# A change to a kernel

A Trainium2 kernel in Tile. Each change is traced through the code before it is run; then its result is given, and at the end why.

## The inputs

From the reference program:

~~~python
D_MODEL = 2048
BATCH = 1
SEQ = 512
DEPTH = 1
MEM_LEN = 256
ROPE_THETA = 500000.0
EPS = 1e-6
Q_BLOCK = 128
NEG = -1e30
NSA_HEADS = 16
NSA_KV_HEADS = 4
NSA_HPG = NSA_HEADS // NSA_KV_HEADS
NSA_DK = 96
NSA_DV = 64
NSA_ROT = NSA_DK // 4
CMP_BLOCK = 32
CMP_STRIDE = 16
SEL_BLOCK = 64
SEL_TOPK = 16
WINDOW = 512
MLA_HEADS = 16
MLA_NOPE = 64
MLA_ROPE = 32
MLA_DV = 64
MLA_Q_RANK = 512
MLA_KV_RANK = 256
XA_HEADS = 4
XA_DIM = 128
D_FF = 4 * D_MODEL
SPLITS = (NSA_HEADS * NSA_DK,
          NSA_KV_HEADS * NSA_DK, NSA_KV_HEADS * NSA_DV,
          NSA_KV_HEADS * NSA_DK, NSA_KV_HEADS * NSA_DV,
          NSA_KV_HEADS * NSA_DK, NSA_KV_HEADS * NSA_DV,
          NSA_HEADS * 3,
          MLA_Q_RANK, MLA_KV_RANK, MLA_ROPE,
          D_MODEL, D_MODEL)
D_IN = (NSA_HEADS * NSA_DK + 3 * NSA_KV_HEADS * (NSA_DK + NSA_DV) + NSA_HEADS * 3
        + MLA_Q_RANK + MLA_KV_RANK + MLA_ROPE + 2 * D_MODEL)
kernel_name = 'hybrid_nsa_mla_gated_block'
~~~

The reference program's inputs, by name, type and shape:

~~~text
x: float32 [1, 512, 2048]
mem: float32 [1, 256, 2048]
g_mix: float32 [1, 2048]
w_in: float32 [1, 2048, 8400]
cmp_pos_k: float32 [1, 32, 96]
cmp_w1_k: float32 [1, 3072, 96]
cmp_w2_k: float32 [1, 96, 96]
cmp_pos_v: float32 [1, 32, 64]
cmp_w1_v: float32 [1, 2048, 64]
cmp_w2_v: float32 [1, 64, 64]
mla_g_q: float32 [1, 512]
mla_w_uq: float32 [1, 512, 1536]
mla_g_kv: float32 [1, 256]
mla_w_uk: float32 [1, 256, 1024]
mla_w_uv: float32 [1, 256, 1024]
w_o_nsa: float32 [1, 1024, 2048]
w_o_mla: float32 [1, 1024, 2048]
w_out: float32 [1, 2048, 2048]
g_xattn: float32 [1, 2048]
g_mem: float32 [1, 2048]
xa_wq: float32 [1, 2048, 512]
xa_wkv: float32 [1, 2048, 1024]
xa_wo: float32 [1, 512, 2048]
g_mlp: float32 [1, 2048]
w_ff1: float32 [1, 2048, 8192]
w_ff2: float32 [1, 8192, 2048]
g_final: float32 [2048]
~~~

## The kernel

This version passes the check below. Parts that the changes do not touch are left out, as marked.

~~~python
from collections import deque
from contextlib import ExitStack
import numpy as np
import concourse.bass as bass
import concourse.tile as tile
from concourse import mybir
F32 = mybir.dt.float32
F32R = mybir.dt.float32r
AF = mybir.ActivationFunctionType
OP = mybir.AluOpType
S, D, DFF, MEM = 512, 2048, 8192, 256
KT = D // 128
# ... lines 13 to 18 left out
SC_XA = 128 ** -0.5
N_SLOTS, N_PAIRS, PAIR = 40, 5, 2112
O_KC, O_VC, O_KS, O_VS, O_KW, O_VW, O_G, O_CQ, O_GA, O_GB = (
    1536, 1920, 2176, 2560, 2816, 3200, 3456, 3504, 4304, 6352)
LAG, LEAD = 2, 0.22
# ... lines 24 to 30 stand in the diff
    (("q", 0), ("q", 1), ("q", 2), ("vc", 2), ("vc", 3), ("g", 0)),
    (("ks", 0), ("kw", 0), ("q", 3), ("q", 4), ("vs", 0), ("vw", 0)),
    (("ks", 1), ("kw", 1), ("q", 5), ("q", 6), ("vs", 1), ("vw", 1)),
    (("q", 7), ("q", 8), ("q", 9), ("q", 10), ("q", 11)),
    (("ks", 2), ("kw", 2), ("q", 12), ("q", 13), ("vs", 2), ("vw", 2)),
    (("ks", 3), ("kw", 3), ("q", 14), ("q", 15), ("vs", 3), ("vw", 3)))
# ... lines 37 to 60 left out
G_MIX, G_XA, G_MEM, G_MLP, G_Q, G_KV, G_N = 0, 16, 32, 48, 64, 68, 70
M_PK, M_PV, M_W2K, M_W2V, M_N = 0, 32, 64, 160, 224
O_PART = {"q": 0, "kc": O_KC, "vc": O_VC, "ks": O_KS, "vs": O_VS, "kw": O_KW, "vw": O_VW, "g": O_G}
def part_cols(nm):
    return 48 if nm == "g" else 64 if nm[0] == "v" else 96
def _col(v):
    return np.ascontiguousarray(v.reshape(-1, 128).T)
def _units(a):
    u = {}
    w = a["w_in"][0].reshape(KT, 128, -1)
# ... lines 71 to 143 left out
class HL:
    def __init__(self, hi, lo):
        self.hi, self.lo = hi, lo
        self.hr, self.lr = hi.bitcast(F32R), lo.bitcast(F32R)
    def __getitem__(self, k):
        o = HL.__new__(HL)
        o.hi, o.lo, o.hr, o.lr = self.hi[k], self.lo[k], self.hr[k], self.lr[k]
        return o
class Slots:
# ... lines 153 to 155 left out
        self.free, self.of, self.low = deque(range(n)), {}, n
        self.lent, self.out = deque(), {}
        self.puts, self.since = 0, deque([0] * n)
        self.newer = False
    def get(self):
        return self.take(max(0, len(self.free) - KEEP) if self.newer else 0)
# ... lines 162 to 168 left out
    def add(self, pool, n):
        m = self.size
        self.more, self.size = pool, m + n
        self.free.extend(range(m, m + n))
        self.since.extend([self.puts] * n)
    def plain(self):
        if not self.lent or len(self.free) > KEEP and self.since[0] < self.lent[0][1]:
            return self.take(0)
        t = self.lent.popleft()[0]
        self.out[id(t)] = t
        return t
    def put(self, t):
        self.puts += 1
        if id(t) in self.out:
            self.lent.append((self.out.pop(id(t)), self.puts))
        else:
            self.free.append(self.of.pop(id(t))[0])
            self.since.append(self.puts)
    def lend(self, *areas):
        self.puts += 1
        self.lent.extend((t, self.puts) for t in areas)
BLOCKS = ((0, 0), (0, 1), (1, 1), (1, 1), (0, 1), (1, 0), (1, 0))
def dram(tag):
    if tag[0] != "wo":
        return tag
    _, n, c, i = tag
    return "wo", c, *BLOCKS[n], i
class Stream:
    RAW, HLB, LOOK = 2, 3, 4
    def __init__(self, k, dram_w, order, info, first_load=False):
        self.k, self.dram, self.order, self.info = k, dram_w, order, info
        self.first_load = first_load
        self.raw = [k.slots.get() for _ in range(self.RAW)]
        self.hl = [(k.slots.get(), k.slots.get()) for _ in range(self.HLB)]
        self.n = self.nd = self.ns = self.nl = self.nr = self.warm = 0
        self.late = deque()
        self.log = []
        self.last = len([t for t in order if t[0] not in ("gt", "f1", "f2")]) if order else 0
        self.at, self.user, self.sums = {}, {}, {}
    def src(self, tag):
        off, c = self.info[dram(tag)]
        return bass.AP(tensor=self.dram.tensor, offset=self.dram.offset + off, ap=[[c, 128], [1, c]])
# ... lines 211 to 227 left out
    def done(self, t):
# ... lines 229 to 289 left out
    def trim(self):
        self._low(0)
        i = (self.n - 1) % self.HLB
        for t in [*self.raw, *(t for j, h in enumerate(self.hl) if j != i for t in h)]:
            self.k.slots.put(t)
        self.raw, self.hl = [], [self.hl[i]]
# ... lines 296 to 299 left out
    def get(self, tag):
        n = self.n
        self.n += 1
        if self.order is None:
            self.log.append(tag)
            return HL(*self.hl[0])
        assert self.order[n] == tag, (self.order[n], tag)
        self._split(2 * (n + self.HLB) - 1)
        while self.nl < 2 * n + 2:
            self._low(len(self.late) - 1)
        c = self.info[dram(tag)][1]
        h, l = self.hl[n % self.HLB]
        return HL(h[:, :c], l[:, :c])
# ... lines 313 to 316 left out
def drain(g):
    for _ in g:
        pass
class Side:
# ... lines 321 to 323 left out
        self.post = None
        self.pace = 1.0
        self.acc = self.pacc = 0.0
    def add(self, g):
        self.q.append(g)
    def step(self):
# ... lines 330 to 337 left out
    def end_post(self):
        while self.post is not None:
            self.starved = False
            self.step_post()
            if self.starved and not self.step():
                raise RuntimeError("no area is free")
# ... lines 344 to 355 left out
    def drain(self):
        self.end_post()
        while self.step():
            pass
        self.k.settle()
        self.acc = 0
class Layer:
    def __init__(self, tc, ctx, a, order, info):
# ... lines 364 to 379 left out
        self.d_nsa = dr.tile([8, 128, 512], F32, name="d_nsa")
# ... lines 381 to 385 left out
        self.slots = Slots(sp, "s", N_SLOTS, 1024)
        self.pairs = Slots(sp, "d", N_PAIRS - 2, PAIR)
# ... lines 388 to 390 left out
        self.W = Stream(self, a["wts"], self.parts[0], info, True)
        self.bg = None
        cp = self.cp
        self.gains = cp.tile([128, G_N], F32, name="gains")
# ... lines 395 to 399 left out
        self.ident, self.ones = c[:, C_ID:C_ID + 128], c[:, C_ONE:C_ONE + 1]
        self.PP = cp.tile([128, 2560], F32, name="PP")
        self.P = [self.PP[:, 1280 * i:1280 * i + 1280] for i in range(2)]
        self.pi = self.pti = 0
# ... lines 404 to 409 stand in the diff
        t.matmul(ps, a.hr, b.lr, start=False, stop=False)
        t.matmul(ps, a.lr, b.hr, start=False, stop=last)
    def mm_x(self, ps, a, b, first, last):
        t = self.nc.tensor
        t.matmul(ps, a.hr, b.hr, start=first, stop=False)
        t.matmul(ps, a.lr, b.hr, start=False, stop=False)
        t.matmul(ps, a.hr, b.lr, start=False, stop=last)
    def split(self, o, src, scale=None):
        nc = self.nc
        if scale is None:
            nc.scalar.copy(o.hr, src)
            nc.vector.tensor_sub(o.lr, src, o.hi)
        else:
            nc.scalar.activation(o.hr, src, AF.Copy, scale=scale)
            nc.vector.scalar_tensor_tensor(o.lr, src, scale, o.hi, op0=OP.mult, op1=OP.subtract)
# ... lines 425 to 428 left out
    def later(self, kind, runs, f):
        self.lows.append([self.n_mm if kind == "mm" else self.n_st, runs, f, kind])
    def split_late(self, o, src, scale=None, runs=0, kind="st"):
        nc = self.nc
        if scale is None:
            nc.scalar.copy(o.hr, src)
            low = lambda: nc.vector.tensor_sub(o.lr, src, o.hi)
        else:
            nc.scalar.activation(o.hr, src, AF.Copy, scale=scale)
            low = lambda: nc.vector.scalar_tensor_tensor(o.lr, src, scale, o.hi, op0=OP.mult, op1=OP.subtract)
# ... lines 439 to 441 left out
        for _, _, f, _ in now:
# ... lines 443 to 447 left out
    def new_st(self):
        self.n_st += 1
        self.settle(lambda e: e[3] == "st" and e[0] <= self.n_st - 3)
        return self.psst.tile([128, 512], F32, name="st")
# ... lines 452 to 454 left out
    def slot_hl(self, rows=128, n=512):
        t = self.slots.get()
        h = HL(t[:rows, :n], t[:rows, 512:512 + n])
        h.slot = t
        return h
    def put(self, *hs):
        for h in hs:
            t = h.slot if isinstance(h, HL) else h
            (self.pairs if id(t) in self.pairs.of else self.slots).put(t)
    def halves(self, n):
        sl = [self.slots.get() for _ in range((n + 1) // 2)]
        return [sl[i // 2][:, (i % 2) * 512:(i % 2) * 512 + 512] for i in range(n)], sl
# ... lines 467 to 481 left out
        ps = self.new_st()
# ... lines 483 to 487 left out
        ps = self.new_st()
# ... lines 489 to 492 left out
    def sumsq(self, src, k, sq, acc):
        nc = self.nc
        if k == 0:
            nc.scalar.activation(acc, src, AF.Square)
        else:
            nc.scalar.activation(sq, src, AF.Square)
            nc.gpsimd.tensor_add(acc, acc, sq)
# ... lines 500 to 513 left out
    def heads_T(self, n, take):
        for v in range(n):
            while not self.slots.free:
                self.side.starved = True
                yield
            ps = self.new_st()
            for tt in range(4):
                self.nc.tensor.transpose(ps[:96, tt * 128:tt * 128 + 128], self.Rv(tt, 512)[:, v * 96:v * 96 + 96],
                                         self.ident)
            h = self.slot_hl(96)
            self.split_late(h, ps[:96, :], runs=2)
            take(h)
            yield
        self.settle()
    def chunk(self, name, c, ncols, evac, rate, nk=16, per=2, xs=None, on_k=None):
        xs = xs or self.X
        ps = [self.new_mm()[:, :ncols] for _ in range(4)]
# ... lines 531 to 550 left out
    def ft(self, name, f, xs, rate=0.0, n=512, on_k=None, turn=0):
        ps = self.new_mm()[:, :n]
# ... lines 553 to 570 left out
    def scores(self, item):
# ... lines 572 to 593 left out
        def step(i):
# ... lines 595 to 634 left out
    def values(self, item):
# ... lines 636 to 639 left out
        n_groups, st = len(groups), {}
# ... lines 641 to 660 left out
        def pv(n):
            if item["first"] and n == 0:
                self.O = self.new_o()
            for kt in groups[n]:
# ... lines 665 to 668 left out
                if mem:
                    self.mm(o, v, h, first, last)
                    continue
                nc.tensor.matmul(o, v, h.hr, start=first, stop=last and kt == 4, skip_group_check=True)
                if kt < 4:
                    nc.tensor.matmul(o, v, h.lr, start=False, stop=last, skip_group_check=True)
            if item["last"] and n == n_groups - 1:
                item["fin"](self.O)
        def step(n):
# ... lines 678 to 681 left out
        return [lambda n=n: step(n) for n in range(n_groups + LAG)]
    def attend(self, items, start=None):
        if start:
            start()
        for it in items:
            a = self.scores(it)
            b = self.values(self.prev) if self.prev else []
            done = self.prev and self.prev.get("done")
            self.prev = it
            for f in merge(a, b, LEAD):
                self.settle(lambda e: e[1] <= 0 or e[3] == "x")
                f()
                yield
            if it.get("read"):
                it["read"]()
            if done:
                done()
    def flush(self):
        for f in self.values(self.prev):
            self.settle(lambda e: e[1] <= 0 or e[3] == "x")
            f()
            yield
        if self.prev.get("done"):
            self.prev["done"]()
        self.prev = None
    def out_pair(self, h, dram):
        def fin(O):
            nc = self.nc
            p = slice(64 * (h % 2), 64 * (h % 2) + 64)
            s = self.ost[:, :]
            nc.scalar.copy(s[p, :], O[0:64, :])
            def rest():
# ... lines 714 to 719 stand in the diff
        nc, a = self.nc, self.a
        self.X = [self.slot_hl() for _ in range(KT)]
        self.xraw, self.xslots = self.halves(8)
        self.x0 = self.slots.get()
        nc.sync.dma_start(self.x0[:, :129], a["x0"][:, :129])
        self.xd = 1
        self.W.prime(0)
        nc.scalar.dma_start(self.gains, a["gains"])
# ... lines 728 to 730 left out
        nc.scalar.activation(first, first, AF.Copy, scale=first[:, 0:1])
        self.xload(1)
        self.W.prime(1)
# ... lines 734 to 742 left out
        z, ps = z.bitcast(F32R), self.new_st()
        for _ in range(8):
            self.nc.tensor.matmul(ps, z[:, :128], z, start=True, stop=True)
        self.put(t)
    def new_acc(self):
        s = self.acc_slot = self.slots.get()
        self.acc, self.macc = s[:, :512], s[:, 512:768]
# ... lines 750 to 752 left out
    def xload(self, upto):
        while self.xd <= upto and self.xd < KT:
            self.nc.sync.dma_start(self.xraw[self.xd % 6], self.a["xT"][self.xd])
            self.xd += 1
    def xsplit(self, k):
        self.split(self.X[k], self.xraw[k % 6], self.gains[:, G_MIX + k:G_MIX + k + 1])
    def x0split(self, o):
        self.split(self.X[0][:, o], self.x0[:, 1:513][:, o], self.x0[:, :1])
    def xprep(self, k):
        for j in (1,) if k == 0 else (2,) if k == 1 else (3, 4) if k == 2 else (k + 2,):
            if j < KT:
                self.xsplit(j)
        self.sumsq(self.xraw[k % 6] if k else self.x0[:, 1:513], k, self.xraw[6 + k % 2], self.acc)
# ... lines 766 to 768 left out
    def proj(self):
# ... lines 770 to 794 left out
        for c, parts in enumerate(CHUNKS):
# ... lines 796 to 801 left out
            self.chunk("P", c, n, evac, 0 if c < 2 else T["r0"] if c == 2 else T["r1"],
                       on_k=on_k0 if c == 0 else on_k1 if c == 1 else None)
# ... lines 804 to 810 left out
    def proj_post(self, c):
# ... lines 812 to 818 left out
        if g is not None:
# ... lines 820 to 822 left out
            kp, vs = self.pairs.get(), self.slots.get()
# ... lines 824 to 862 left out
        if c in READY:
            h0, h1 = READY[c]
            g = h0 // 4
            def start():
# ... lines 867 to 870 left out
                ks, c = self.grp[g][1], self.kcc[:, g * 32:g * 32 + 32]
# ... lines 872 to 887 left out
        ps = self.new_st()
# ... lines 889 to 897 left out
    def compress(self):
# ... lines 899 to 913 left out
        def fetch():
            if not pieces:
                return
            nm, d, p0 = pieces.popleft()
            n = 8 * d
            w1, rw = a["w1" + nm][:, p0 * d:p0 * d + n], self.slots.get()
            nc.sync.dma_start(rw[:d, :n], w1)
            if nm == "v":
                nc.sync.dma_start(rw[64:, :n], w1)
            raws.append((nm, d, p0, rw))
        def split():
            if not raws:
                return
            nm, d, p0, rw = raws.popleft()
            n = 8 * d
            wh = self.slots.get()
            if nm == "k":
                wl = self.slots.get()
                w = HL(wh[:, :n], wl[:, :n])
                nc.scalar.copy(w.hr[:d], rw[:d, :n])
                nc.vector.tensor_sub(w.lr[:d], rw[:d, :n], w.hi[:d])
                ready.append((p0, w, [wh, wl]))
            else:
                w = wh.rearrange("p (t e) -> p t e", t=8)
                r3, wr = rw[:, :n].rearrange("p (t e) -> p t e", t=8), w.bitcast(F32R)
                nc.scalar.copy(wr[:, :, :64], r3)
                nc.vector.tensor_sub(wr[:, :, 64:], r3, w[:, :, :64])
                ready.append((p0, wr, [wh]))
            self.put(rw)
        fetch()
        fetch()
        for _ in range(3):
# ... lines 946 to 991 left out
    def cmp_taps(self, nm, p0, w, acc):
# ... lines 993 to 995 left out
        for i in range(8):
            late, q = divmod(p0 + i, 16)
# ... lines 998 to 1000 left out
            if nm == "k":
# ... lines 1002 to 1005 left out
                yield
            else:
                mm(acc[:, o], w[:, i, :], self.vc2.bitcast(F32R)[:, run], first)
                if i % 2:
                    yield
    def nsa_items(self, g, heads):
        kp, ks, kw, vs, _ = self.grp[g]
        vr, vcr = vs.bitcast(F32R), self.vcc.bitcast(F32R)
        its = []
        for h in heads:
            gate = [lambda i, c=3 * h + b: self.G[:, i, c:c + 1] for b in range(3)]
            q, last = self.q[h], h % 4 == 3
            its.append({"q": q, "k": ks, "gate": gate[1], "cgate": self.G[:, :, 3 * h], "first": True, "last": False,
                        "both": self.grp[g][4],
                        "v": lambda kt: vcr[:, g, :] if kt == 4 else vr[:, kt * 128:kt * 128 + 128]})
            its.append({"q": q, "k": kw, "gate": gate[2], "first": False, "last": True,
                        "fin": self.out_pair(h, self.d_nsa),
# ... lines 1023 to 1025 left out
            if last:
                its[-1]["done"] = lambda: self.put(vs, *([self.nsa_slot] if g == 3 else []))
        return its
    def proj_m(self, rate):
# ... lines 1030 to 1032 left out
        self.cq, self.ckv, self.cpairs = [], [], []
        def evac(c):
            def f(tt, ps):
                nc.scalar.activation(self.Rv(tt, NC_M[c]), ps, AF.Copy, scale=self.rx[:, tt:tt + 1])
            return f
        def post(c):
            for tt in range(4):
                r = self.Rv(tt, 512)
                sq = self.gst
                n = 384 if c == 0 else 128
                nc.scalar.activation(sq[:, :n], r[:, :n], AF.Square, accum_out=self.ssq[:, 4 * c + tt:4 * c + tt + 1])
                if c:
                    nc.scalar.activation(sq[:, 128:384], r[:, 128:384], AF.Square, accum_out=self.ssk[:, tt:tt + 1])
                    self.rope(r[:, 384:416].rearrange("p (n d) -> p n d", n=1), 1, 0, ROT_B, C_CB, C_SB, tt)
                    nc.gpsimd.tensor_copy(r[:, 416:448], r[:, 384:416])
                yield
            for j in range(3):
                ps = self.new_st()
                for tt in range(4):
# ... lines 1052 to 1060 stand in the diff
                yield
            self.settle()
            if c:
                nc.vector.tensor_add(self.ssq[:, :4], self.ssq[:, :4], self.ssq[:, 4:8])
                nc.vector.tensor_scalar(self.ssq[:, 4:8], self.ssk, 2.0, None, op0=OP.mult)
        ml = self.mem_load()
# ... lines 1067 to 1075 stand in the diff
        self.put(self.X[-1])
        drain(ml)
    def mla_q(self, q, rate):
        nc = self.nc
        out = []
        def evac(tt, ps):
            nc.scalar.activation(self.Rv(tt, 384), ps, AF.Copy, scale=self.rq[:, tt:tt + 1])
        def post():
            for tt in range(4):
                self.rope(self.Rv(tt, 384).rearrange("p (n d) -> p n d", n=4), 4, DV, ROT_B, C_CB, C_SB, tt)
                yield
            yield from self.heads_T(4, out.append)
# ... lines 1088 to 1094 stand in the diff
        vv = vs[:, :2048].rearrange("p (h k d) -> p h k d", h=4, k=4)
        def evac(tt, ps):
            sc = self.rkv[:, tt:tt + 1]
            r = self.Rv(tt, 384).rearrange("p (n d) -> p n d", n=4)
            p = ps.rearrange("p (w n d) -> p w n d", w=2, n=4)
            nc.scalar.activation(r[:, :, :64], p[:, 0], AF.Copy, scale=sc)
            nc.gpsimd.tensor_copy(r[:, :, 64:], self.Rv(tt, 512)[:, None, 416:448].to_broadcast([128, 4, 32]))
            hi, lo = vv[:, :, tt, :64], vv[:, :, tt, 64:]
# ... lines 1103 to 1110 stand in the diff
        for j in range(4):
            its.append({"q": qs[j], "k": ks[j], "first": True, "last": True,
                        "fin": self.out_pair(4 * q + j, self.d_mla),
                        "v": lambda kt, o=512 * j: vr[:, o + kt * 128:o + kt * 128 + 128],
                        "read": lambda j=j: self.put(qs[j], ks[j])})
        its[-1]["done"] = lambda: self.put(vs)
        return its
    def wn(self, c, rate, on_k=None):
        nc = self.nc
        st, sl = self.halves(4)
        def evac(tt, ps):
            nc.scalar.copy(st[tt], ps)
            nc.scalar.dma_start(self.d_n[tt][:, 512 * c:512 * c + 512], st[tt])
# ... lines 1124 to 1192 stand in the diff
            self.nc.sync.dma_start(self.gl[c][tt].rearrange("p (s n) -> p s n", s=2),
                                   self.d_g[tt].rearrange("p (s n) -> p s n", s=2)[:, :, 512 * c:512 * c + 512])
    def mixed(self, c):
        g = self.gl.pop(c)
        for f in range(4):
# ... lines 1198 to 1201 left out
            yield
        self.put(*g)
    def mix(self):
        v = self.nc.vector
        self.rp = [self.pairs.get() for _ in range(4)]
        self.RES = [self.rp[d // 4][:, d % 4 * 512:d % 4 * 512 + 512] for d in range(KT)]
        self.S, self.rows = {}, []
        self.gated(0)
        for c in range(4):
            if c < 3:
                self.gated(c + 1)
            def evac(tt, ps, g=self.gl[c]):
                x = g[tt][:, 512:]
                v.scalar_tensor_tensor(x, x, 1.0, ps, op0=OP.add, op1=OP.mult)
                v.tensor_add(g[tt][:, :512], g[tt][:, :512], x)
            def on_k(k):
                if c > 1 and k == 7:
                    self.s_low(0, c - 2)
                elif c > 1 and k == 6:
                    self.s_high(0, c - 2)
                if c > 1 and k % 2:
                    t = self.slots.get()
                    d = 2 * len(self.rows)
                    self.rows.append(t)
                    for e in range(2):
                        self.nc.sync.dma_start(t[:, 512 * e:512 * e + 512], self.a["xT"][d + e])
            self.chunk("wm", c, 512, evac, 0, nk=8, xs=self.M, on_k=on_k)
            self.side.post = self.mixed(c)
# ... lines 1230 to 1232 left out
    def s_sum(self, n, i):
# ... lines 1234 to 1236 left out
        if n == 1 and i == 0:
            self.mp = self.pairs.get()
# ... lines 1239 to 1260 left out
    def w_out(self):
        nc, v = self.nc, self.nc.vector
        banks = [[self.new_mm() for _ in range(4)], None]
        self.acc, sq = self.PP[:, 2048:], [self.PP[:, 512 * i:512 * i + 512] for i in range(2)]
# ... lines 1265 to 1283 left out
        for n in range(7):
# ... lines 1285 to 1289 left out
            elif n == 6:
                self.put(self.rp[2], self.rp[3])
            for c in range(4):
                ps = banks[which][c]
                for i in range(2):
                    w = self.W.get(("wo", n, c, i))
                    S = self.S.get((n, i))
                    for kk in range(4):
# ... lines 1298 to 1301 left out
                        if kk == 1:
                            self.W.mid()
                            if n == 0 and c == 1:
                                for _ in range(2):
                                    self.side.step_post()
                                if i:
                                    self.side.end_post()
# ... lines 1309 to 1321 left out
            for i in range(2):
                self.put(self.S[n, i].hi, self.S[n, i].lo)
        while ready:
# ... lines 1325 to 1327 left out
    def mm7(self, ps, a, b, first, last):
        m = self.nc.tensor.matmul
        m(ps, a.hr, b.hr, start=first, stop=False, skip_group_check=True)
        m(ps, a.hr, b.lr, start=False, stop=False, skip_group_check=True)
# ... lines 1332 to 1357 stand in the diff
            if k == 0:
                ps = self.new_st()
                for t in range(2):
                    nc.tensor.matmul(ps[:, t:t + 1], self.macc[:, t * 128:t * 128 + 128], self.ones,
                                     start=True, stop=True)
                nc.vector.tensor_scalar(self.ssq[:, 8:], ps[:, :2], 0.25, None, op0=OP.mult)
        ps = self.ft("mk", h, self.MX, rate, n=256, on_k=on1 if h == 1 else None)
        self.later("mm", 1, lambda: nc.scalar.copy(self.kf[:, h * 256:h * 256 + 256], ps))
    def mem_v(self, rate):
        nc = self.nc
        ps = [self.new_mm() for _ in range(2)]
        for u in range(8):
            w = self.W.get(("mv", u, 0))
            for kk in range(2):
                k = 2 * u + kk
                for i in range(2):
                    self.mm(ps[i], self.MX[k][:, i * 128:i * 128 + 128], w[:, kk * 512:kk * 512 + 512], k == 0, k == 15)
                    self.side.run(rate, i == 1)
                if kk == 0:
                    self.W.mid()
        for i in range(2):
            nc.scalar.copy(self.vf[:, i * 512:i * 512 + 512], ps[i])
    def mem_scale(self):
        nc = self.nc
        t = self.slots.get()
        rbm = t[:, :256]
        self.bcast(self.rm, rbm, 2)
        k = self.kf.rearrange("p (h m) -> p h m", h=4)
        nc.vector.tensor_mul(k, k, rbm[:, None, :].to_broadcast([128, 4, 256]))
        for i in range(2):
            v = self.vf[:, i * 512:i * 512 + 512]
            nc.scalar.activation(v, v, AF.Copy, scale=self.rm[:, i:i + 1])
        self.put(t)
    def cross(self, rate):
        nc = self.nc
        self.pt = [self.slot_hl() for _ in range(LAG + 1)]
        tmp, sl = self.halves(2)
        self.oX = [self.slot_hl() for _ in range(4)]
        ks, vs = ((self.slots.get(), self.slots.get()) for _ in range(2))
        K, V = HL(*ks), HL(*vs)
        raw, qs = [], []
        def query(h):
            t = tmp[h % 2]
            nc.vector.tensor_mul(t, raw[h], self.rbc)
            q = self.slot_hl()
            self.split(q, t)
# ... lines 1404 to 1410 left out
        def on_k(h, k):
            if h == 0 and k == 0:
                self.split(K, self.kf)
                self.split(V, self.vf)
            elif h == 0 and k == 15:
                self.rx2 = self.col_stats(self.acc, "rx2")
            elif h == 1 and k == 5:
                self.bcast(self.rx2, self.rbc)
                query(0)
            elif h == 1 and k == 9 or h > 1 and k == 4:
                attention(h - 1)
# ... lines 1422 to 1426 left out
        for _ in range(N_PAIRS):
# ... lines 1428 to 1432 left out
        for f in range(4):
            ps = [self.new_mm() for _ in range(4)]
            for h in range(2):
                w = self.W.get(("xo", f, h))
                for kk in range(2):
                    k = 2 * h + kk
                    if f == 0 and k == 3:
                        self.side.drain()
# ... lines 1441 to 1469 left out
    def res_use(self, d, mlp):
        for t in range(2):
            self.nc.scalar.activation(mlp.x(d, t), self.RES[d][:, 256 * t:256 * t + 256], AF.Copy,
                                      scale=self.gains[:, G_MLP + d:G_MLP + d + 1])
class Mlp:
# ... lines 1475 to 1479 left out
    NP = 7 * CH
    N = 8 * NP
# ... lines 1482 to 1486 left out
        k.slots.newer = True
        self.k, self.nc, self.W = k, k.nc, k.W
        self.raw, self.hl, self.chain, self.third = {}, {}, {}, {}
        self.S, self.sums, self.m = {}, {}, None
# ... lines 1491 to 1495 left out
        self.A = {(t, h): [k.slots.plain() for _ in range(2)] for t in range(2) for h in range(2)}
    def x(self, d, t):
        return self.A[t, d // 8][d // 4 % 2][:, d % 4 * 256:d % 4 * 256 + 256]
# ... lines 1499 to 1502 left out
    def load(self, i):
# ... lines 1504 to 1514 left out
        else:
            t = (self.third if n == 4 else self.chain)[j]
            self.nc.gpsimd.dma_start(t, src, accum_op=OP.add)
        self.raw[i] = t
    def high(self, i):
        t = HL(self.k.slots.get(), self.k.slots.get())
        self.nc.scalar.copy(t.hr, self.raw[i])
        self.hl[i] = t
    def low(self, i):
        t, r = self.hl[i], self.raw.pop(i)
        self.nc.vector.tensor_sub(t.lr, r, t.hi)
        if i // 4 % 7 >= 4:
            self.k.put(r)
    def loads(self, upto):
        while self.nl < upto:
            self.load(self.nl)
            self.nl += 1
    def prep(self, i):
        n = self.N
        self.loads(min(i + 2, n))
        while self.nh < min(i + 2, n):
            self.high(self.nh)
            self.nh += 1
        while self.no < min(i + 1, n):
            self.low(self.no)
            self.no += 1
        self.loads(min(i + 2 + LOADS, n))
    def block(self, c, a):
        if c < self.CH:
            t = self.k.slots.plain()
            self.A[a] = [t]
            self.nc.sync.dma_start(t, self.k.d_u[c, a[1], a[0]].rearrange("p k n -> p (k n)"))
    def blocks(self, p):
# ... lines 1548 to 1550 left out
        elif c >= 0:
# ... lines 1552 to 1555 left out
    def add(self, n, h, o):
        v, A = self.adder(), self.A
        if n == 1:
            v.tensor_sub(o, A[1, 0][h], A[1, 1][h])
        elif n == 2:
            v.tensor_sub(o, self.m[h], A[0, 0][h])
        elif n == 3:
# ... lines 1563 to 1579 stand in the diff
                self.m = [self.k.slots.plain()]
            t = self.m[0]
            self.add(n, 0, t)
        x = HL(self.k.slots.get(), self.k.slots.get())
        self.nc.scalar.copy(x.hr, t)
        self.S[p, h] = (x, t)
    def stat_low(self, p, h):
        x, t = self.S[p, h]
        self.nc.vector.tensor_sub(x.lr, t, x.hi)
        n, put = self.kind(p), self.k.put
        if p >= self.NP:
            if n == 4:
                put(*self.m, *self.A[0, 0], *self.A[1, 0])
            elif n >= 5:
                put(t)
        else:
            if p == 4:
                put(self.A[1, 0][h])
            if p >= self.NP - 7:
                put(t)
    def ahead(self, step):
        if step < 2:
            self.stat(0, step)
            self.prep(step - 1)
        else:
            self.stat_low(0, step - 2)
            self.prep(step - 1)
    def run(self, out):
        k = self.k
        if self.W.order is None:
            self.W.log += [("f1", c, h, b, i) for c in range(8) for h in range(2) for b in range(2) for i in range(4)]
            self.W.log += [("f2", t, h) for t in range(DFF // 128) for h in range(2)]
        for t in range(4):
            self.jobs.append((3 + 3 * t, lambda t=t: self.res_T(3, t)))
# ... lines 1614 to 1685 left out
        m(ps, a.hr, b.hr, start=first, stop=False, skip_group_check=True)
        m(ps, a.hr, b.lr, start=False, stop=False, skip_group_check=True)
        m(ps, a.lr, b.hr, start=False, stop=last, skip_group_check=True)
# ... lines 1689 to 1691 left out
        _, blk, sign = self.USE[n]
# ... lines 1693 to 1715 left out
    def use2(self, p, ps, ts=range(2)):
        n = self.kind(p)
        _, (a, b), sign = self.USE[n]
# ... lines 1719 to 1740 left out
        ps, u = self.bank() if q == 3 else k.new_st() if t % 2 else k.new_o(), self.half()
# ... lines 1742 to 1750 left out
        ps, u = self.bank(), self.us[self.nu % 6]
# ... lines 1752 to 1772 left out
        return bass.AP(tensor=g.tensor, offset=g.offset + 1024 * b, ap=[[0, 128], [1, 1024]])
    def end(self, p, X, r):
# ... lines 1775 to 1793 left out
        r2 = self.rstd([2], between=lambda: v.tensor_add(self.row(3, 0), X[2], self.row(3, 0)))
# ... lines 1795 to 1797 left out
        for e, ps in enumerate((X[3][:, :256], y[:, :256])):
# ... lines 1799 to 1825 left out
        for i, (a, b) in enumerate(((0, 128), (128, 512), (512, 1024))):
            self.times(3, r, a, b)
            nc.sync.dma_start(self.out[3][:, a:b], self.R[3, 0][:, a:b])
            if i < 2:
                a, b = ends[i]
                x = self.R[3, 1][:, a:b]
                nc.scalar.activation(x, x, AF.Copy, scale=r)
# ... lines 1833 to 1839 left out
    def rstd(self, ts, name=None, between=None):
# ... lines 1841 to 1843 left out
        nc.vector.tensor_reduce(s, self.cols[:, 4 * ts[0]:4 * ts[0] + 4 * n].rearrange("p (t q) -> p t q", q=4),
                                axis=mybir.AxisListType.X, op=OP.add)
# ... lines 1846 to 1848 left out
    def scaled(self, t, b, r, queue):
        x, nc = self.R[t, b], self.nc
        nc.scalar.activation(x, x, AF.Copy, scale=r)
        queue.dma_start(self.out[t][:, 1024 * b:1024 * b + 1024], x)
    def times(self, t, r, a, b):
        x = self.R[t, 0][:, a:b]
        self.nc.vector.scalar_tensor_tensor(x, x, r, self.gain[0][:, a:b], op0=OP.mult, op1=OP.mult)
    def both(self, t, b, r):
        x = self.R[t, b]
        self.nc.vector.scalar_tensor_tensor(x, x, r, self.gain[b], op0=OP.mult, op1=OP.mult)
        self.nc.sync.dma_start(self.out[t][:, 1024 * b:1024 * b + 1024], x)
class Gates(Mlp):
    CH = 4
    NP = 7 * CH
    N = 4 * NP
# ... lines 1864 to 1866 left out
    def __init__(self, k):
        k.slots.newer = True
        self.k, self.nc, self.W = k, k.nc, k.W
        self.raw, self.hl, self.chain, self.third = {}, {}, {}, {}
        self.S, self.sums, self.m, self.C = {}, {}, None, {}
        self.nl = self.nh = self.no = 0
        self.half_rx = k.cp.tile([128, 4], F32, name="hrx")
        self.nc.vector.tensor_scalar(self.half_rx, k.rx, 0.5, None, op0=OP.mult)
    def adder(self):
        return self.nc.gpsimd
    def tag(self, p, h, b, j):
# ... lines 1878 to 1919 stand in the diff
        for t in k.lent:
            k.pairs.put(t)
    def part(self, p, j, ps, ts):
        n, k = self.kind(p), self.k
        B, S = self.hl[4 * p + j], self.S[p, j // 2][0]
        first, last = self.FIRST[n] and j == 0, j == 3
        for t in range(2):
            for i in range(2):
                o = (2 * j + i) % 4 * 256 + 128 * t
                self.mm(ps[t], S[:, o:o + 128], B[:, 512 * i:512 * i + 512], first and i == 0, last and i == 1)
                if self.tail:
                    k.side.run(self.rate, False)
# ... lines 1932 to 1941 stand in the diff
        if j % 2:
            k.put(S.hi, S.lo)
    def rows(self, dram, blk, c):
        a, b = blk
        o = 1024 * c + 512 * b
        return dram[2 * a:2 * a + 2, :, o:o + 512].rearrange("t p n -> p t n")
    def before(self, c, n):
        if c < 2 and n > 2:
# ... lines 1950 to 1956 stand in the diff
            C[blk] = self.k.slots.plain()
        for t in range(2):
            o = C[blk][:, 512 * t:512 * t + 512]
            if n < 3:
                nc.scalar.copy(o, ps[t])
                continue
            if n == 3:
                nc.vector.tensor_sub(o, ps[t], o)
            elif n == 4:
                nc.vector.tensor_sub(o, o, ps[t])
            elif n == 5:
                nc.vector.tensor_add(o, ps[t], o)
            tt = 2 * blk[0] + t
            nc.scalar.activation(o, ps[t] if n == 6 else o, AF.Tanh, scale=self.half_rx[:, tt:tt + 1])
        if n < 3:
            return
        o = C.pop(blk)
        if c < 2:
# ... lines 1975 to 1981 stand in the diff
        k.gl = {}
        m = k.load_o(k.d_mla, k.M)
        for _ in m:
            yield
        W = Stream(k, k.a["wts"], k.parts[1], k.info)
        W.log = k.W.log
        k.W = W
        k.W.prime(2)
        yield
        k.W.mid()
        yield
        k.W.mid()
        yield
def _emit(tc, ctx, a, order, info):
# ... lines 1996 to 1998 left out
    L.proj_m(T["r2"])
    L.side.pace = 1.0
    g = L.mla()
    L.W.end()
    g.run(T["rt"])
# ... lines 2004 to 2007 left out
def _host(inputs):
    a = {k: np.asarray(v) for k, v in inputs.items()}
    u = _units(a)
    L = _emit(_Null(), _Null(), {k: _Null() for k in ("xT", "x0", "memT", "gains", "cst", "sml", "w1k", "w1v", "wts", "gfin", "out")},
              None, None)
    order = L.W.log
    kept = list(dict.fromkeys(dram(t) for t in order))
    assert len(set(order)) == len(order) and len(kept) == len(u)
# ... lines 2016 to 2024 left out
    sml[:96, M_PK:M_PK + 32] = a["cmp_pos_k"][0].T
    sml[:64, M_PV:M_PV + 32] = a["cmp_pos_v"][0].T
    sml[:96, M_W2K:M_W2K + 96] = a["cmp_w2_k"][0]
    sml[:64, M_W2V:M_W2V + 64] = a["cmp_w2_v"][0]
    gains = np.concatenate([_col(a[n][0]) for n in ("g_mix", "g_xattn", "g_mem", "g_mlp")]
# ... lines 2030 to 2052 left out
~~~

## The check

Each version is built for the chip and then run in the instruction-level simulator with its race detector on. The run must end, and the outputs must be finite and agree with the reference within bounds. A version can fail by a data race, a semaphore race, a deadlock, NaN or inf, wrong values, a read of memory that it has not written, or a refusal by the build. The simulator fills memory that was never written with NaN and refuses most reads of bytes that still belong to an earlier tile. Tile gives a tile its slot at its first write; tiles of one tag take their slots in the order in which the code first writes them, while other ready work may be reordered; a deadlock over slots is found when the kernel is built. The race detector takes semaphore waits and drains, with what follows from them, as order. Queue order serves between TensorE's matmuls and transposes, except in the row-tile case below; on another engine it does not order a compute instruction's write after an earlier compute instruction's read, whatever the distance. It also counts as data races, when nothing orders them, two engines on one PSUM bank and 32-partition quadrant, reads included; two matmuls from different row tiles of one tiling mode into one bank and quadrant; and two Pool instructions in which different Q7 cores both read or both write the same 16 partitions, the cores being counted from each operand's start partition. A wait on an engine's compute instruction covers its earlier compute instructions. Most reads of SBUF or PSUM bytes last written under another tensor's name are refused, padding included.

## Change 1, to the kernel above

~~~diff
--- before.py
+++ after.py
@@ -24,7 +24,7 @@
 AH = 3
 KEEP = 4
 AHEAD, LOADS = 3, 3
-T = dict(pace=0.75, r0=3.7, r1=4.05, r2=4.0, rk=1.1, ru=2.6, rw=3.4, rt=0.8)
+T = dict(pace=0.75, r0=3.7, r1=4.05, r2=3.0, rk=1.15, ru=2.9, rv=3.7, r3=2.6, rw=3.9, rt=0.9)
 NC_M = (384, 416)
 CHUNKS = (
     (("kc", 0), ("kc", 1), ("kc", 2), ("kc", 3), ("vc", 0), ("vc", 1)),
@@ -404,6 +404,7 @@
         self.prev = None
         self.side = Side(self)
         self.lows, self.n_st, self.n_mm = [], 0, 0
+        self.stored = set()
     def mm(self, ps, a, b, first, last):
         t = self.nc.tensor
         t.matmul(ps, a.hr, b.hr, start=first, stop=False)
@@ -714,6 +715,7 @@
                 nc.vector.tensor_add(s[p, :], O[64:128, :], s[p, :])
                 if h % 2:
                     nc.scalar.dma_start(dram[h // 2], s)
+                    self.stored.add((id(dram), h // 2))
             self.later("o", 1, rest)
         return fin
     def start(self):
@@ -1052,9 +1054,9 @@
                     nc.tensor.transpose(ps[:, tt * 128:tt * 128 + 128], self.Rv(tt, 512)[:, j * 128:j * 128 + 128],
                                         self.ident)
                 f = c * 3 + j
-                if f % 2 == 0:
-                    self.cpairs.append(self.pairs.get())
-                t, o = self.cpairs[-1], 1024 * (f % 2)
+                if f % 2 == 0 or f > 3:
+                    self.cpairs.append((self.pairs if f < 4 else self.slots).get())
+                t, o = self.cpairs[-1], 1024 * (f % 2) if f < 4 else 0
                 h = HL(t[:, o:o + 512], t[:, o + 512:o + 1024])
                 self.split_late(h, ps, self.gains[:, G_Q + f:G_Q + f + 1], runs=2)
                 (self.cq if f < 4 else self.ckv).append(h)
@@ -1067,9 +1069,7 @@
         def on_k(k):
             if k:
                 self.put(self.X[k - 1])
-            if k > 4:
-                for _ in range(2):
-                    next(ml, None)
+            next(ml, None)
         for c in range(2):
             self.chunk("M", c, NC_M[c], evac(c), rate, on_k=on_k if c else None)
             self.side.post = post(c)
@@ -1088,7 +1088,7 @@
         self.chunk("uq", q, 384, evac, rate, nk=4, xs=self.cq)
         self.side.post = post()
         return out
-    def mla_kv(self, q, rate):
+    def mla_kv(self, q, qs, rate):
         nc = self.nc
         out = []
         vs = self.pairs.get()
@@ -1103,8 +1103,12 @@
             nc.scalar.activation(hi.bitcast(F32R), p[:, 1], AF.Copy, scale=sc)
             nc.vector.scalar_tensor_tensor(lo.bitcast(F32R), p[:, 1], sc, hi, op0=OP.mult, op1=OP.subtract)
         self.chunk("ukv", q, 512, evac, rate, nk=2, xs=self.ckv)
-        self.side.post = self.heads_T(4, out.append)
-        return out, vs
+        def post():
+            yield from self.heads_T(4, out.append)
+            self.side.add(self.attend(self.mla_items(q, qs, out, vs)))
+            if q == 3:
+                self.side.add(self.flush())
+        self.side.post = post()
     def mla_items(self, q, qs, ks, vs):
         its = []
         vr = vs.bitcast(F32R)
@@ -1124,69 +1128,64 @@
         self.chunk("wn", c, 512, evac, rate, nk=8, xs=self.N, on_k=on_k)
         self.put(*sl)
     def mla(self):
-        nc = self.nc
-        self.side.add(self.flush())
         self.kf, self.vf = self.slots.get(), self.slots.get()
         for h in range(2):
             self.mem_k(h, T["rk"])
         self.mem_v(T["rk"])
-        self.side.drain()
         r = self.rsqrt(self.ssq, 10, 512, "rq", room=self.gst)
         self.rq, self.rkv, self.rm = r[:, :4], r[:, 4:8], r[:, 8:]
-        self.N = []
-        self.bg = nsa = self.load_o(self.d_nsa, self.N)
-        qs = self.mla_q(0, 0)
-        self.bg = None
-        self.mem_k(2, 0)
-        ks, vs = self.mla_kv(0, 0)
-        self.mem_k(3, 0)
-        self.side.drain()
+        qs = self.mla_q(0, T["ru"])
+        self.mem_k(2, T["rk"])
+        self.mla_kv(0, qs, T["rv"])
+        self.mem_k(3, T["rk"])
         self.put(self.macc_slot, *self.mslots)
         self.mem_scale()
-        self.bg = nsa
-        for q in range(4):
-            self.side.add(self.attend(self.mla_items(q, qs, ks, vs)))
-            if q < 3:
-                qs = self.mla_q(q + 1, T["ru"])
-            if q == 0:
+        self.N = []
+        self.bg = self.load_o(self.d_nsa, self.N)
+        for q in range(1, 4):
+            qs = self.mla_q(q, T["ru"] if q > 1 else T["r3"])
+            self.mla_kv(q, qs, T["rw"] if q > 1 else T["r3"])
+            if q == 1:
                 drain(self.bg)
                 self.bg = None
-            if q < 3:
-                self.wn(q, T["rw"])
-                ks, vs = self.mla_kv(q + 1, T["rw"])
-                self.side.drain()
-        self.side.add(self.flush())
-        self.side.end_post()
+            self.wn(q - 1, T["rw"])
         self.put(*self.cpairs, *self.R)
         self.lent = []
+        self.lend()
+        g = Gates(self)
+        self.bg = g.fetch()
+        def on_k(k):
+            if k:
+                self.put(self.N[k - 1])
+            if k == 5:
+                drain(self.bg)
+                g.loads(4)
+            if k == 6:
+                self.W.trim()
+            if k > 5:
+                g.ahead(k - 6)
+        self.wn(3, T["rw"], on_k)
+        self.put(self.N[-1])
+        self.bg = None
+        return g
+    def lend(self):
         while self.pairs.free:
             t = self.pairs.get()
             self.lent.append(t)
             self.slots.lend(t[:, :1024], t[:, 1024:2048])
-        g = Gates(self)
-        self.bg = g.fetch()
-        def on_k(k):
-            for _ in range(2):
-                next(self.bg, None)
-            if k == 6:
-                drain(self.bg)
-                self.W.trim()
-            if k > 5:
-                g.ahead(k - 6)
-        self.wn(3, T["rw"], on_k)
-        self.put(*self.N)
-        self.bg = None
-        return g
-    def load_o(self, dram, out):
-        st, sl = self.halves(2)
-        for j in range(8):
-            self.nc.sync.dma_start(st[j % 2], dram[j])
-            if j:
-                self.split(out[-1], st[(j - 1) % 2])
-            out.append(self.slot_hl())
+    def load_o(self, dram, out, lag=3):
+        raw = []
+        for j in range(8 + lag):
+            if j < 8:
+                while (id(dram), j) not in self.stored or not self.slots.free:
+                    yield
+                raw.append(self.slot_hl())
+                self.nc.sync.dma_start(raw[j].lr, dram[j].bitcast(F32R))
+            if j >= lag:
+                h = raw[j - lag]
+                self.split(h, h.lo)
+                out.append(h)
             yield
-        self.split(out[-1], st[1])
-        self.put(*sl)
     def gated(self, c):
         self.gl[c] = [self.slots.get() for _ in range(4)]
         for tt in range(4):
@@ -1332,26 +1331,28 @@
         m(ps, a.lr, b.hr, start=False, stop=last, skip_group_check=True)
     def mem_load(self):
         nc = self.nc
-        self.MX = []
-        self.mslots = []
-        st, sl = self.halves(6)
-        self.macc, self.macc_slot = st[4][:, :256], sl[2]
-        for j in range(3):
-            nc.sync.dma_start(st[j], self.a["memT"][j])
-        for j in range(8):
-            b = st[j % 4]
-            if j + 3 < 8:
-                nc.sync.dma_start(st[(j + 3) % 4], self.a["memT"][j + 3])
-            self.mslots.append(self.slots.get())
+        self.MX, self.mslots = [], []
+        while not self.slots.free:
+            yield
+        self.macc_slot = self.slots.get()
+        self.macc, sq = self.macc_slot[:, :256], self.macc_slot[:, 512:]
+        for j in range(9):
+            if j < 8:
+                while not self.slots.free:
+                    yield
+                t = self.slots.get()
+                self.mslots.append(t)
+                nc.sync.dma_start(t.bitcast(F32R).rearrange("p (e x n) -> p e x n", e=2, x=2)[:, :, 1],
+                                  self.a["memT"][j].bitcast(F32R).rearrange("p (e n) -> p e n", e=2))
             for e in range(2):
-                k = 2 * j + e
-                x, s = b[:, e * 256:e * 256 + 256], self.mslots[j][:, 512 * e:512 * e + 512]
-                h = HL(s[:, :256], s[:, 256:])
-                self.split(h, x, self.gains[:, G_MEM + k:G_MEM + k + 1])
-                self.MX.append(h)
-                self.sumsq(x, k, st[5][:, e * 256:e * 256 + 256], self.macc)
-                yield
-        self.put(*sl[:2])
+                if j:
+                    k, s = 2 * j - 2 + e, self.mslots[j - 1][:, 512 * e:512 * e + 512]
+                    h, g = HL(s[:, :256], s[:, 256:]), self.gains[:, G_MEM + 2 * j - 2 + e:G_MEM + 2 * j - 1 + e]
+                    nc.scalar.activation(h.hr, h.lo, AF.Copy, scale=g)
+                    self.sumsq(h.lo, k, sq[:, e * 256:e * 256 + 256], self.macc)
+                    nc.vector.scalar_tensor_tensor(h.lr, h.lo, g, h.hi, op0=OP.mult, op1=OP.subtract)
+                    self.MX.append(h)
+                    yield
     def mem_k(self, h, rate):
         nc = self.nc
         def on1(k):
@@ -1563,17 +1564,19 @@
             v.tensor_add(o, self.m[h], A[0, 1][h])
         elif n == 4:
             v.tensor_sub(o, A[0, 0][h], A[1, 0][h])
+    def fresh(self, n, h):
+        if h == 0:
+            self.sums[n] = [self.k.slots.plain() for _ in range(2)]
+        self.add(n, h, self.sums[n][h])
+        if h:
+            self.m = self.sums[n]
     def stat(self, p, h):
         n, first = self.kind(p), p < self.NP
         if self.SIDE[n]:
             t = self.A[self.SIDE[n]][h]
         elif first:
             if p < 7:
-                if h == 0:
-                    self.sums[n] = [self.k.slots.plain() for _ in range(2)]
-                self.add(n, h, self.sums[n][h])
-                if h:
-                    self.m = self.sums[n]
+                self.fresh(n, h)
             t = self.sums[n][h]
         else:
             if n == 1:
@@ -1878,42 +1881,64 @@
         return "gt", p // 7, h, b, j
     def fetch(self):
         k, nc = self.k, self.nc
-        st, sl = k.halves(4)
-        self.A = {(t, h): [k.slots.plain() for _ in range(2)] for h in range(2) for t in range(2)}
-        for d in range(3):
-            nc.sync.dma_start(st[d % 4], k.a["xT"][d])
-        for d in range(KT):
-            if d + 3 < KT:
-                nc.sync.dma_start(st[(d + 3) % 4], k.a["xT"][d + 3])
+        self.A = {}
+        for h in range(2):
             for t in range(2):
-                nc.scalar.activation(self.x(d, t), st[d % 4][:, 256 * t:256 * t + 256], AF.Copy,
-                                     scale=k.gains[:, G_MIX + d:G_MIX + d + 1])
-            yield
-        k.put(*sl)
+                self.A[t, h] = [k.slots.plain() for _ in range(2)]
+                for i in range(2):
+                    d = 8 * h + 4 * i
+                    nc.sync.dma_start(self.A[t, h][i].rearrange("p (k n) -> p k n", k=4),
+                                      k.a["xT"][d:d + 4, :, 256 * t:256 * t + 256].rearrange("k p n -> p k n"))
+        for h in range(2):
+            for t in range(2):
+                yield
+                for i in range(2):
+                    d = G_MIX + 8 * h + 4 * i
+                    x = self.A[t, h][i].rearrange("p (k n) -> p k n", k=4)
+                    nc.gpsimd.tensor_mul(x, x, k.gains[:, d:d + 4][:, :, None].to_broadcast([128, 4, 256]))
+        self.presum(1)
+    def presum(self, n):
+        if n > 4:
+            return
+        self.m = self.sums.get(n - 1)
+        self.sums[n] = [self.k.slots.plain() for _ in range(2)]
+        for h in range(2):
+            self.add(n, h, self.sums[n][h])
+    def fresh(self, n, h):
+        pass
     def ahead(self, step):
+        if step:
+            self.stat_low(0, step - 1)
         self.stat(0, step)
         self.prep(step)
-        self.stat_low(0, step)
     def run(self, rate):
         k = self.k
         if self.W.order is None:
             self.W.log += [("gt", c, h, b, i) for c in range(4) for h in range(2) for b in range(2) for i in range(4)]
         sets = [[k.new_mm() for _ in range(2)] for _ in range(2)]
         self.tail, self.rate = True, rate
-        self.late = self.after()
+        self.late, self.done = self.after(), deque()
         for p in range(self.NP):
             c, n = divmod(p, 7)
             ps = sets[(self.USE[n][0] + c) % 2]
             self.before(c, n)
+            if p < 4:
+                self.presum(p + 2)
             for j in range(4):
+                if p == j == 0:
+                    self.stat_low(0, 1)
                 self.prep(4 * p + j + AHEAD)
                 if p + 1 < self.NP:
                     (self.stat_low if j % 2 else self.stat)(p + 1, j // 2)
                 self.part(p, j, ps, range(2))
                 if p > self.NP - 6:
                     next(self.late, None)
-            self.use(c, n, ps)
+            while self.done and self.done[0][0] < p:
+                k.put(self.done.popleft()[1])
+            self.use(p, c, n, ps)
         drain(self.late)
+        while self.done:
+            k.put(self.done.popleft()[1])
         k.slots.newer = False
         assert len(k.slots.lent) == 2 * len(k.lent) + 2 and not k.slots.out
         k.slots.lent.clear()
@@ -1932,10 +1957,7 @@
                     if not k.side.q:
                         k.side.drain()
                         k.put(*k.pt, k.og_slot)
-                        while k.pairs.free:
-                            a = k.pairs.get()
-                            k.lent.append(a)
-                            k.slots.lend(a[:, :1024], a[:, 1024:2048])
+                        k.lend()
                         k.slots.lend(k.PP[:, :1024], k.PP[:, 1024:2048])
                         self.tail = False
         k.put(B.hi, B.lo)
@@ -1950,7 +1972,7 @@
             self.w = self.k.slots.plain()
             self.nc.sync.dma_start(self.w.rearrange("p (t n) -> p t n", t=2), self.rows(self.k.d_n, self.USE4[n], c))
     USE4 = {3: (0, 1), 4: (1, 1), 5: (0, 0), 6: (1, 0)}
-    def use(self, c, n, ps):
+    def use(self, p, c, n, ps):
         nc, C = self.nc, self.C
         _, blk, sign = self.USE[n]
         if n in (0, 1, 2, 6):
@@ -1975,7 +1997,7 @@
             nc.vector.scalar_tensor_tensor(o, o, 1.0, self.w, op0=OP.add, op1=OP.mult)
             self.k.put(self.w)
         nc.scalar.dma_start(self.rows(self.k.d_g, blk, c), o.rearrange("p (t n) -> p t n", t=2))
-        self.k.put(o)
+        self.done.append((p, o))
     def after(self):
         k = self.k
         k.M = []
~~~

### Trace

1. Hunks in order.
- `T`: new rates `rv`, `r3`, and others altered.
- `self.stored = set()`: a Python set of (id of DRAM tile, pair index).
- `out_pair`: adds to that set after the scalar-queue store of `s`.
- `proj_m`: parts 4 and 5 take a slot each instead of a half of a pair tile.
- `on_k`: one `next(ml, None)` per k.
- `mla_kv`: takes `qs`, and its post queues the attention items; at q 3 it queues `flush`.
- `mla`: the drains go; `load_o` becomes background after `mem_scale`; N tiles are put one by one; `lend` is factored out.
- `load_o`: no staging tiles; DMA straight into `raw[j].lr`, split in place, lag 3.
- `mem_load`: no staging tiles; DMA into the low halves of `mslots`, split in place.
- `Mlp.fresh`: factored out of `stat`.
- `Gates.fetch`, `presum`, `fresh`, `ahead`, `run`, `use`: whole-tile DMAs of xT, a GpSimd multiply, sums made ahead, and output tiles put late through `done`.

2. `T`. Are all the names defined that are used? `rk`, `ru`, `rv`, `r3`, `rw`, `rt`, `r2`, `r0`, `r1`, `pace` are all keys of the new dict, so every printed use finds its key.

3. `proj_m` pairs. f = 0: 0 % 2 == 0, a pair tile at o = 0. f = 1: the same tile at o = 1024. f = 2 and 3: the second pair tile. f = 4: slot, o = 0, halves [0:512] and [512:1024]. f = 5: `f > 3` holds, so a new slot. A slot is 1024 wide and the halves fit. `self.put(*self.cpairs, ...)` sends each to its pool through `id(t) in self.pairs.of`. This holds.

4. `mem_load` indices. Tile j takes memT[j], [128, 512]. The destination is `t` viewed as p e x n with e = 2, x = 2, n = 256, index x = 1: columns 256..511 and 768..1023. For j = 1, e = 0: k = 0, s = `mslots[0][:, 0:512]`, lo = columns 256..511. For j = 8, e = 1: k = 15, the last gains column of G_MEM. The halves match the DMA's columns. `sumsq` reads `h.lo` before the vector write of `h.lr` over the same bytes in program order, an order that Tile tracks and fences. `sq` is columns 512..1023 of `macc_slot`, written by Square before `gpsimd.tensor_add` reads it; `macc` at k = 0 is written first. Values agree.

5. `mem_load` operand legality. The added line is `nc.sync.dma_start(t.bitcast(F32R).rearrange(...)[:, :, 1], self.a["memT"][j].bitcast(F32R).rearrange(...))`. The removed one was `nc.sync.dma_start(st[j], self.a["memT"][j])`, both sides plain float32. Does the view as float32r matter on this queue? The Trainium skill, DMA: Bandwidth & Descriptors, ties three features to an issuing engine at build time. Casting during a DMA belongs to SWDGE, GpSimd alone. It counts a float32r source as float32, so any DMA whose destination is float32r is a cast, even when the source was also viewed as float32r. Here the destination is float32r and the issuer is `nc.sync`, an HWDGE queue. The cast is therefore asked of an engine that may not do it. By the page this is refused when the instruction is built; nothing in the printed lines moves it to GpSimd.

6. Is it reached? `ml = self.mem_load()` is advanced by `next(ml, None)` in `on_k` and ended by `drain(ml)` in `proj_m`, which `_emit` calls unconditionally. The loop at j = 0 issues that DMA on its first trip once a slot is free. Eight such DMAs are emitted on every build. Does any printed DMA before the change use a float32r destination? `xload`, `fetch` in `compress`, `gated` and `block` all use plain tiles; `rw` is loaded plain and only `wh` is bitcast for the engines. So the printed code offers no other instance of this form.

7. `load_o` legality. `self.nc.sync.dma_start(raw[j].lr, dram[j].bitcast(F32R))`: `HL.lr` is `lo.bitcast(F32R)`. Same form, same queue, eight times for d_nsa and eight for d_mla. The in-place split that follows reads `h.lo` twice, writes `h.hr` on scalar and then `h.lr` over its own input at the same addresses; arithmetic gives lo = x - hi, as intended.

8. `load_o` progress. `while (id(dram), j) not in self.stored or not self.slots.free: yield` under `drain(self.bg)` spins in Python for ever if the last NSA pair is not stored by then. The stored flag of the last pair is set by `rest`, which follows the values of the last NSA head; those run while the first MLA item's scores run, queued by the post of `mla_kv(0)`. Between lie `mem_k(3)`, `mla_q(1)` and `mla_kv(1)` with rates 1.15, 2.6 and 2.6. Whether the side queue gets there depends on `Side.run`, left out. This stays open and is only a possibility. The id keys are of `self.d_nsa` and `self.d_mla`, objects that live as long as the layer, so they cannot alias.

9. `Gates.fetch`. `A[t, h][i]` is a 1024-column tile; viewed as k = 4, n = 256, it takes xT[d:d+4, :, 256t:256t+256], and `x(d, t)` reads tile d // 4 % 2 at d % 4 * 256. They match. Both DMA sides are plain views, no float32r. The `tensor_mul` on GpSimd has SBUF operands only, with a broadcast gain; legal.

10. `presum`. `fetch` makes n = 1 from A alone. p = 0 makes 2 with `m = sums[1]`, p = 1 makes 3 with `sums[2]`, p = 2 makes 4, p = 3 asks for 5 and returns. `stat(p + 1)` at p = 0 reads `sums[1]`, at p = 1 `sums[2]`, each made before. `add` for n = 4 reads A[0, 0] and A[1, 0], made before p == 4 puts A[1, 0]. Ordered well.

11. `ahead`. Step 0: `stat(0, 0)`, `prep(0)`. Step 1: `stat_low(0, 0)`, `stat(0, 1)`, `prep(1)`. Then `stat_low(0, 1)` at p = j = 0 in `run`, before `part`. Complete, each half once.

12. `done`. `use` appends (p, o); puts happen when an entry's p is below the current one, and the tail loop empties the rest before the `out` assertion. No tile is put twice, since `C.pop(blk)` yields each once.

13. Weighing. The sure finding is steps 5 to 7: a DMA from the sync queue into a float32r destination is a cast, which HWDGE may not do, and it is emitted unconditionally from `mem_load` first. The spin of step 8 is only possible. The forecast is that the build refuses the kernel at the first float32r DMA of `mem_load`.

Verdict before the run: the build refuses it (chance of passing: 22 in 100).

### Result

The version was refused by the build.

~~~text
ValueError: only gpsimd can initiate dmas that cast (dtypes that differ, or float32r to float32r), but attempted to cast in_=AP(tensor=DRamTensorHandle(name='memT', shape=VecI64([8, 128, 512]), dtype=dt.float32r, base_partition=0, manual_sbuf_range=None, manual_base_name=None, donated_from=None), offset=0, ap=[[512, 128], [256, 2], [1, 256]], const_val=None, runtime_checks=(), dep_tracking_offset=None) to out=AP(tensor=Tile(name='s9_4482', shape=VecI64([128, 1024]), dtype=dt.float32r, base_partition=0, manual_sbuf_range=None, manual_base_name=None, donated_from=None), offset=256, ap=[[1024, 128], [512, 2], [1, 256]], const_val=None, runtime_checks=(), dep_tracking_offset=None)
  line 1074, in proj_m: self.chunk("M", c, NC_M[c], evac(c), rate, on_k=on_k if c else None)
  line 537, in chunk: on_k(k)
  line 1072, in on_k: next(ml, None)
  line 1345, in mem_load: nc.sync.dma_start(t.bitcast(F32R).rearrange("p (e x n) -> p e x n", e=2, x=2)[:, :, 1],
~~~

## Trying a fix

Step 5 found it: line 1345 in `mem_load` sends `memT` [8, 128, 512] through sync into float32r tile `s9_4482`, the refused float32r-to-float32r cast. Step 7's `load_o` repeats it. Raw values need plain buffers; a gpsimd cast would not preserve them reliably for `lo`.

~~~diff
--- before.py
+++ after.py
@@ -1174,5 +1174,8 @@
             self.lent.append(t)
             self.slots.lend(t[:, :1024], t[:, 1024:2048])
-    def load_o(self, dram, out, lag=3):
+    def load_o(self, dram, out, lag=1):
+        while not self.slots.free:
+            yield
+        st, sl = self.halves(2)
         raw = []
         for j in range(8 + lag):
@@ -1181,10 +1184,11 @@
                     yield
                 raw.append(self.slot_hl())
-                self.nc.sync.dma_start(raw[j].lr, dram[j].bitcast(F32R))
+                self.nc.sync.dma_start(st[j % 2], dram[j])
             if j >= lag:
                 h = raw[j - lag]
-                self.split(h, h.lo)
+                self.split(h, st[(j - lag) % 2])
                 out.append(h)
             yield
+        self.put(*sl)
     def gated(self, c):
         self.gl[c] = [self.slots.get() for _ in range(4)]
@@ -1336,5 +1340,5 @@
             yield
         self.macc_slot = self.slots.get()
-        self.macc, sq = self.macc_slot[:, :256], self.macc_slot[:, 512:]
+        self.macc, sq, raw = self.macc_slot[:, :256], self.macc_slot[:, 256:512], self.macc_slot[:, 512:]
         for j in range(9):
             if j < 8:
@@ -1343,15 +1347,16 @@
                 t = self.slots.get()
                 self.mslots.append(t)
-                nc.sync.dma_start(t.bitcast(F32R).rearrange("p (e x n) -> p e x n", e=2, x=2)[:, :, 1],
-                                  self.a["memT"][j].bitcast(F32R).rearrange("p (e n) -> p e n", e=2))
             for e in range(2):
                 if j:
                     k, s = 2 * j - 2 + e, self.mslots[j - 1][:, 512 * e:512 * e + 512]
                     h, g = HL(s[:, :256], s[:, 256:]), self.gains[:, G_MEM + 2 * j - 2 + e:G_MEM + 2 * j - 1 + e]
-                    nc.scalar.activation(h.hr, h.lo, AF.Copy, scale=g)
-                    self.sumsq(h.lo, k, sq[:, e * 256:e * 256 + 256], self.macc)
-                    nc.vector.scalar_tensor_tensor(h.lr, h.lo, g, h.hi, op0=OP.mult, op1=OP.subtract)
+                    x = raw[:, e * 256:e * 256 + 256]
+                    nc.scalar.activation(h.hr, x, AF.Copy, scale=g)
+                    self.sumsq(x, k, sq, self.macc)
+                    nc.vector.scalar_tensor_tensor(h.lr, x, g, h.hi, op0=OP.mult, op1=OP.subtract)
                     self.MX.append(h)
                     yield
+            if j < 8:
+                nc.sync.dma_start(raw, self.a["memT"][j])
     def mem_k(self, h, rate):
         nc = self.nc
~~~

Every DMA named in the cause now has plain float32 on both sides, and only the splits write the float32r tiles. `mem_load` stages in the idle half of `macc_slot`, so it takes no more slots. `load_o` holds one extra slot, with lag 1 for its two halves, and returns it; a wait for a free slot could then spin. Faults that the refusal hid, in the in-advance sums or the late puts, remain possible. Chance of passing: 56 in 100.

The patched version read memory that it had not written, or went out of bounds.

~~~text
RuntimeError: Attempt to read data for sbuf tensor s16_5096 (id: 297) accessed memory that's potentially conflicting with
  - s16_113 (line 165, 
~~~

### A second try, on top of the first

The refusal is gone; a fault that it hid now shows. The message, cut after `line 165,`, says that a read of `s16_5096` meets bytes of the earlier `s16_113`; line 165 belongs to the latter. The tile is likely `kf`. `mem_k(3)` only queues `nc.scalar.copy(self.kf[:, h * 256:h * 256 + 256], ps)` through `later("mm", 1, ...)`, for columns 768 to 1023. `Side.drain` ended with `settle()`, which emitted that copy before `mem_scale` read all of `kf`. The change deleted that drain, and `new_st` settles only "st" entries. The copy has to be emitted first, and settling only "mm" entries leaves attention queued. Another deleted drain stood before `rsqrt`; `end_post` there makes sure that `post(1)`, whose last lines finish `ssq`, has ended.

~~~diff
--- before.py
+++ after.py
@@ -1133,4 +1133,5 @@
             self.mem_k(h, T["rk"])
         self.mem_v(T["rk"])
+        self.side.end_post()
         r = self.rsqrt(self.ssq, 10, 512, "rq", room=self.gst)
         self.rq, self.rkv, self.rm = r[:, :4], r[:, 4:8], r[:, 8:]
@@ -1139,4 +1140,5 @@
         self.mla_kv(0, qs, T["rv"])
         self.mem_k(3, T["rk"])
+        self.settle(lambda e: e[3] == "mm")
         self.put(self.macc_slot, *self.mslots)
         self.mem_scale()
~~~

All four column blocks of `kf` are now written before `mem_scale` reads and rescales them, and no late copy can overwrite scaled keys. `end_post` does nothing where the post has already ended. Neither line takes a slot or drains attention. What remains is that the cut message fits `kf` only by reasoning, and that the simulator has not yet judged the in-advance sums and late puts. Chance of passing: 72 in 100.

The patched version passed the check.

The pass confirms that the two lines together close the unwritten read; neither was run alone. That the tile is `kf` was inferred, with `new_mm` left out and `settle` printed only in part. The patch cures the fault for the simulator; it was not run on a chip. It gives up loading in place, `lag=3` and overlapped `memT` pieces. Not "the idle half of `macc_slot`": `sq` held columns 512 to 1023, and only 256 to 511 were idle. Whether `post(1)` was still open at `rsqrt` rests on left-out lines, those of `Side.run` among them. If it was, `end_post` runs what is left of it, where parts 4 and 5 can each take a slot, so "Neither line takes a slot" holds only where the post had passed them.

## Why change 1 failed

The message's rule decides the refusal: "only gpsimd can initiate dmas that cast (dtypes that differ, or float32r to float32r)". The Trainium skill's page DMA: Bandwidth & Descriptors agrees, so viewing the source as float32r did not make the two sides alike. Before the change, `mem_load` and `load_o` copied plain float32 into staging halves, and `split` made the rounded parts.

If the tile is `kf`, as inferred above, the second fault has another rule. Tile takes its order from the instructions as the code emits them. A copy that `later` holds back in a Python list is no instruction yet, so Tile cannot make a reader emitted before it wait for it. Until the change, `self.side.drain()` stood between `mem_k(3)` and `mem_scale`, and its `settle()` emitted whatever was held back. For each drain that is removed, the writes that its settling emitted must still be emitted before any reader that relied on it.

On a chip. The build refuses this version, so no program exists and nothing reaches a chip.

The trace in hindsight. The forecast was right: step 5 decided it, step 6 showed that the line is reached on every build, and step 7 found the same form in `load_o`. Step 6 has one slip: it says that only `wh` is bitcast, but `HL(wh[:, :n], wl[:, :n])` bitcasts `wl` too.

The trace missed the second fault. Step 1 notes that in `mla` "the drains go", but no step asks whether `mem_scale` and `rsqrt` had relied on their `settle()` and `end_post()`.

Step 8 rested on left-out lines of `Side.run` and was left open. The refusal came only in the second pass of `_emit`: `_host` had first run it on `_Null` objects, `load_o` included, and its spin did not occur there. The patched version keeps both waits in `load_o`, adds one for its staging slot, and passed, so there they ended. The tries do not touch the lines of steps 9 to 12, and with them the patched version passed.

To carry over. When a change alters the dtype of either side of a DMA, check the issuing engine: only GpSimd may issue a DMA that casts, and a float32r destination counts as a cast even from a float32r source. When a change removes a drain, list the deferred writes that it emitted and check that each still comes before its reader.
